# A change to a kernel

A Trainium2 kernel in Tile. Each change is traced through the code before it is run; then its result is given, and at the end why.

## The inputs

From the reference program:

~~~python
D_MODEL = 1024
BATCH = 1
SEQ = 1024
DEPTH = 1
CTX_LEN = 256
GRID_W = 64
N_MIXERS = 3
ALPHA = (2 * DEPTH) ** 0.25
BETA = (8 * DEPTH) ** -0.25
LN_EPS = 1e-6
RMS_EPS = 1e-6
N_MOD = 6
FFN_HIDDEN = -(-8 * D_MODEL // (3 * 256)) * 256
POOL_WINDOWS = (2, 4, 8, 16)
N_POOL_GROUPS = len(POOL_WINDOWS)
POOL_GROUP_DIM = D_MODEL // N_POOL_GROUPS
HGRN_HEAD_DIM = 128
HGRN_HEADS = D_MODEL // HGRN_HEAD_DIM
HGRN_CHUNK = 64
NA_HEAD_DIM = 64
NA_HEADS = D_MODEL // NA_HEAD_DIM
NA_ROWS = 8
NA_COLS = 16
NA_QBLOCK = 16
NA_KBAND = 32
N_POOL_LAYERS = len(range(0, DEPTH, N_MIXERS))
N_HGRN_LAYERS = len(range(1, DEPTH, N_MIXERS))
N_NA_LAYERS = len(range(2, DEPTH, N_MIXERS))
DEPTH_2 = 2
EPS = 1e-6
DA_HEADS = 8
DA_QK_DIM = 64
DA_V_DIM = 2 * DA_QK_DIM
DA_WIDTH = DA_HEADS * DA_V_DIM
Q_BLOCK = 128
ML_HEADS = 4
ML_QK_DIM = 128
ML_V_DIM = 256
ML_WIDTH = ML_HEADS * ML_V_DIM
ML_CHUNK = 128
CONV_WIDTH = 4
SG_GROUPS = 8
SG_CHUNK = 128
SG_WIDTH = 2 * D_MODEL
def setup_inputs(seed=0):
    out = dict(first_inputs(seed))
    for name, value in second_inputs(seed + 1).items():
        if name != "x":
            out[name + "_2"] = value
    return out
def setup_inputs(seed=0):
    import zlib
    import numpy as np
    out = dict(_drawn_inputs(seed))
    spreads = {}
    factors = {'pool_scale': 8.0,
     'l0_b_igate_2': 64.0,
     'l0_conv_b_2': 4.337,
     'l0_lambda_k2_2': 7.049,
     'l1_sg_norm_g_2': 3.525}
    for name, (base, spread) in spreads.items():
        noise = np.random.default_rng([zlib.crc32(name.encode()), seed]).standard_normal(out[name].shape)
        drawn = base * np.exp(spread * noise) if base else spread * noise
        out[name] = __import__('jax').numpy.asarray(drawn.astype(out[name].dtype))
    for name, factor in factors.items():
        out[name] = (out[name] * factor).astype(out[name].dtype)
    return out
~~~

## The kernel

This version passes the check below. Parts that the changes do not touch are left out, as marked.

~~~python
import math
from contextlib import ExitStack
import numpy as np
import concourse.bacc as bacc
import concourse.bass as bass
import concourse.tile as tile
from concourse import mybir
from concourse.bass_utils import run_bass_kernel_spmd
F32 = mybir.dt.float32
F32R = mybir.dt.float32r
BF16 = mybir.dt.bfloat16
AF = mybir.ActivationFunctionType
ALU = mybir.AluOpType
AX = mybir.AxisListType
VEC = {mybir.EngineType.DVE, mybir.EngineType.Activation, mybir.EngineType.Pool}
PSUM = bass.MemoryType.PSUM
DRAM = bass.MemoryType.DRAM
P = 128
S = 1024
D = 1024
KD = D // P
NT = S // P
F = 2816
# ... lines 24 to 30 left out
E_Q, E_K, E_V, E_Z = 0, 1024, 2048, 3072
E_MQ, E_MK, E_MV, E_G, E_MO, E_MZ = 4096, 4608, 5120, 6144, 6152, 7176
C_ID, C_U, NCONST = 0, 128, 256
# ... lines 34 to 45 left out
        lo, hi = w // 2, w - 1 - w // 2
# ... lines 47 to 56 left out
def build(tc, A, out, dbg=None):
# ... lines 58 to 60 left out
    const = es.enter_context(tc.tile_pool(name="const", bufs=1))
    dram = es.enter_context(tc.tile_pool(name="dram", bufs=1, space=DRAM))
    htp = es.enter_context(tc.tile_pool(name="htp", bufs=1))
    wp = es.enter_context(tc.tile_pool(name="wp", bufs=2))
    ps = es.enter_context(tc.tile_pool(name="ps", bufs=2, space=PSUM))
    def dtile(name, shape):
        if name in dbg:
            return dbg[name]
        return dram.tile(shape, F32, name=name, tag=name)
# ... lines 70 to 76 stand in the diff
    acc = [accp_.tile([P, D], F32, name=f"acc{t}", tag=f"acc{t}") for t in range(NT)]
    g2row = accp_.tile([P, D], F32, name="g2row")
    band = wp.tile([P, 4, 512], F32, name="band", tag="wlo")[:, :, 0:384]
# ... lines 80 to 83 left out
    rows = const.tile([P, P], F32, name="rows")
# ... lines 85 to 92 left out
    ident = cst[:, C_ID:C_ID + P]
# ... lines 94 to 102 left out
    junk = const.tile([P, S], BF16, name="junk")
# ... lines 104 to 107 left out
    class HT:
        def __init__(self, name):
            self.hi = [htp.tile([P, KD, 512], F32R, name=f"{name}_hi{h}", tag=f"hi{h}") for h in range(2)]
            self.lo = [htp.tile([P, KD, 512], F32R, name=f"{name}_lo{h}", tag=f"lo{h}") for h in range(2)]
    def alloc_w():
        return [wp.tile([P, KD, 256], F32R, name="w" + n, tag="w" + n) for n in ("hi", "lo")]
    def load_half(srcs, kk):
        raw = wp.tile([P, 4, 256], F32, name="wraw", tag="wraw", bufs=3)
        c0 = 0
        for s in srcs:
            c = s.shape[1]
            nc.sync.dma_start(out=raw[:, :, c0:c0 + c],
                              in_=s[kk * 512:(kk + 1) * 512, :].rearrange("(k p) c -> p k c", p=P))
            c0 += c
        return raw
    def convert_w(w, kk, raw, eng):
# ... lines 124 to 133 stand in the diff
        lo = wp.tile([P, 2, D], F32R, name="wolo", tag="wlo")
        for b in range(2):
            raw = wp.tile([P, D], F32, name="wraw", tag="wraw", bufs=3)
            nc.sync.dma_start(out=raw, in_=src[(2 * j + b) * P:(2 * j + b + 1) * P, :])
            if row is not None:
                nc.gpsimd.tensor_tensor(out=raw, in0=raw, in1=row, op=ALU.mult)
            if scale is None:
                nc.scalar.activation(out=hi[:, b, :], in_=raw, func=AF.Copy)
                nc.vector.tensor_tensor(out=lo[:, b, :], in0=raw, in1=hi[:, b, :].bitcast(F32), op=ALU.subtract)
            else:
                sc = scale(2 * j + b)
                nc.scalar.activation(out=hi[:, b, :], in_=raw, func=AF.Identity, scale=sc)
                nc.vector.scalar_tensor_tensor(out=lo[:, b, :], in0=raw, scalar=sc, in1=hi[:, b, :].bitcast(F32),
                                               op0=ALU.mult, op1=ALU.subtract)
        return hi, lo
    def t_unit(o, w, c0, ht, half, c=P):
        whi, wlo = w
        for k in range(KD):
# ... lines 152 to 158 stand in the diff
        for k in range(KD):
            a, b = ht.hi[h][:, k, ts], ht.lo[h][:, k, ts]
            nc.tensor.matmul(o, lhsT=a, rhs=whi[:, k, :], start=(k == 0), stop=False)
            nc.tensor.matmul(o, lhsT=a, rhs=wlo[:, k, :], start=False, stop=False)
            nc.tensor.matmul(o, lhsT=b, rhs=whi[:, k, :], start=False, stop=(k == KD - 1))
    def n_product(w, ht, evac, order=(0, 1, 2, 3)):
        for pr in order:
            n_pair(w, ht, evac, pr)
    def n_pair(w, ht, evac, pr):
        o = ps.tile([P, 2, 256], F32, name="mm", tag="mm")
# ... lines 169 to 171 left out
    def split_hi(ht, t, src):
        h, ts = t // 4, slice((t % 4) * P, (t % 4 + 1) * P)
        tps = []
        for d in range(2):
            tp = ps.tile([P, 4, P], F32, name="tp", tag="x")
# ... lines 177 to 182 left out
    def split_lo(ht, t, tps):
        h, ts = t // 4, slice((t % 4) * P, (t % 4 + 1) * P)
        for d, tp in enumerate(tps):
            ksl = slice(4 * d, 4 * d + 4)
            nc.vector.tensor_tensor(out=ht.lo[h][:, ksl, ts], in0=tp, in1=ht.hi[h][:, ksl, ts].bitcast(F32),
                                    op=ALU.subtract)
    def mean_square(a):
        ss = const.tile([P, 1], F32, name="ss", bufs=6)
        nc.scalar.activation(out=junk, in_=a, func=AF.Square, accum_out=ss)
        return ss
    def rms_factor(ss):
        nc.vector.tensor_scalar(out=ss, in0=ss, scalar1=1.0 / D, scalar2=EPS, op0=ALU.mult, op1=ALU.add)
        rsqrt(ss, ss)
    def o_unit(o, ops, t):
        n = len(ops)
        for i, (yh, yl, wh, wl) in enumerate(ops):
            for d in range(2):
                ds_ = slice(d * 512, (d + 1) * 512)
                nc.tensor.matmul(o[:, ds_], lhsT=yh(t), rhs=wh[:, ds_], start=(i == 0), stop=False)
# ... lines 202 to 214 stand in the diff
        for j in range(n - 2):
            ys[j], ws[j] = get_y(j), get_w(j)
            for t in range(NT):
                unit((j,), t)
        for j in (n - 2, n - 1):
# ... lines 220 to 230 stand in the diff
        return lambda t: y[:, t * P:(t + 1) * P]
    def bcast(dst, src):
        nc.sync.dma_start(out=dst, in_=src.partition_broadcast(P))
    mw, mb = A["mod_w"][0], A["mod_b"]
# ... lines 235 to 250 left out
        tp = ps.tile([P, 8], F32, name="tp", tag="x")
# ... lines 252 to 254 left out
        tp = ps.tile([P, P], F32, name="tp", tag="x")
# ... lines 256 to 263 left out
    with tc.tile_pool(name="st", bufs=1) as st:
# ... lines 265 to 278 left out
        def add_parts(f, m, k0, k1, c0=0):
# ... lines 280 to 325 left out
        def ln_stats(x, mv):
            bs = const.tile([P, 2, 6], F32, name="bs", bufs=2)
            for i in range(2):
                nc.vector.bn_stats(out=bs[:, i, :], in_=x[:, i * 512:(i + 1) * 512])
            nc.vector.bn_aggr(out=mv, in_=bs)
            nc.vector.tensor_scalar(out=mv[:, 0:1], in0=mv[:, 0:1], scalar1=-1.0, scalar2=None, op0=ALU.mult)
            nc.vector.tensor_scalar(out=mv[:, 1:2], in0=mv[:, 1:2], scalar1=EPS, scalar2=None, op0=ALU.add)
            rsqrt(mv[:, 1:2], mv[:, 1:2])
# ... lines 334 to 341 left out
        def pool_product(t, gs=range(4)):
# ... lines 343 to 376 left out
            o = ps.tile([P, 512], F32, name="mm", tag="mm")
# ... lines 378 to 380 left out
            o = ps.tile([P, 512], F32, name="mm", tag="mm")
# ... lines 382 to 392 left out
        def unit(ws, b, half, prod):
            sg = gate(gate_product(ws, b, half))
            gated(sg, up_product(ws, b, half), half, *prod[b])
# ... lines 396 to 398 left out
                tps[2 * t + d] = o[:, 4 * d:4 * d + 4, :] if t > 4 else ps.tile([P, 4, P], F32, name="tp", tag="x")
# ... lines 400 to 419 left out
        tps, hfs, ys, mv1, shift = {}, {}, {}, {}, {}
# ... lines 421 to 423 left out
        with tc.manual_schedule(engines=VEC | {mybir.EngineType.PE}):
# ... lines 425 to 586 left out
    with tc.tile_pool(name="ff", bufs=1, reuse_waits="tile") as ff:
        w_in, w_out = A["ffn_w_in"][0], A["ffn_w_out"][0]
        nrow = [ff.tile([P, D], F32, name=f"nrow{i}", tag=f"nrow{i}") for i in range(3)]
        NG = NF // 2
        hn_t = HT("hn")
# ... lines 592 to 594 left out
        def get_prod(j):
# ... lines 596 to 609 left out
            else:
                for b in range(2):
                    for half in range(2):
                        unit(ws, b, half, prods)
            if j == 3:
                bcast(nrow[0], A["ln_g"][0, 1:2, :])
                bcast(nrow[1], A["ln_b"][0, 1:2, :])
# ... lines 617 to 641 stand in the diff
    ho = HT("ho")
    even_mixer(tc, locals())
    ht = ho
    odd_mixer(tc, locals())
    es.close()
def even_mixer(tc, L):
    nc = tc.nc
    A, ht, ps, const, dram, cols, ident, identb, maskb, upper = (
        L[n] for n in ("A", "ht", "ps", "const", "dram", "cols", "ident", "identb", "maskb", "upper"))
    load_w, t_unit, n_product, n_pair, rsqrt, bcast, junk, wp = (
        L[n] for n in ("load_w", "t_unit", "n_product", "n_pair", "rsqrt", "bcast", "junk", "wp"))
    load_wo, o_product, by_tile, split_hi, split_lo, mean_square, rms_factor, wog, ho = (
        L[n] for n in ("load_wo", "o_product", "by_tile", "split_hi", "split_lo", "mean_square", "rms_factor", "wog", "ho"))
    y0_d, gt_d, mx_d, x2_d, h1_d = (L[n] for n in ("y0_d", "gt_d", "mx_d", "x2_d", "h1_d"))
    w_in = A["l0_w_in_2"]
    with tc.tile_pool(name="ev", bufs=1, reuse_waits="tile") as ev:
        F5 = [P, 516]
        for tag, n, w_ in (("k0", 8, 516), ("k1", 4, 516), ("q1", 2, 516), ("q0", 2, 516), ("th", 2, 512),
                           ("yn", 2, 512), ("pe0", 2, S), ("aT", 2, S), ("vn0", 1, 514), ("vn1", 1, 514),
                           ("vn2", 1, 514), ("vn3", 1, 514), ("zs0", 1, S), ("zs1", 1, S), ("pe1", 2, S),
                           ("yt", 2, 512), ("ck", 2, 512)):
# ... lines 663 to 681 stand in the diff
        def gate_chain():
            R = 32
            gA, gB = (ev.tile([P, 512], F32, name=f"g{i}", tag="ck", bufs=2) for i in range(2))
            gi = gA[0:R, 0:P]
            gf = gA[0:R, P:2 * P]
# ... lines 687 to 692 stand in the diff
            nc.scalar.activation(out=e1, in_=e1, func=AF.Ln, bias=1.0)
            nc.vector.scalar_tensor_tensor(out=gf, in0=gf, scalar=0.0, in1=e1, op0=ALU.min, op1=ALU.subtract)
            tp = ps.tile([P, R], F32, name="tp", tag="x")
            nc.tensor.transpose(tp, gf, ident[:R, :R])
            lfT = gB[:, 7 * P // 2:7 * P // 2 + R]
            nc.vector.tensor_copy(lfT, tp)
            bc = ps.tile([R, P], F32, name="bc", tag="x")
# ... lines 700 to 748 left out
            tp = ps.tile([P, 3, R], F32, name="tp", tag="x")
# ... lines 750 to 759 left out
        for i in range(2):
            nc.vector.tensor_tensor(out=lp, in0=lv[:, 2 * i, :], in1=lv[:, 2 * i + 1, :], op=ALU.mult)
            nc.vector.tensor_reduce(out=ls[:, i:i + 1], in_=lp, axis=AX.X, op=ALU.add)
        nc.scalar.activation(out=ls[:, 0:2], in_=ls[:, 0:2], func=AF.Exp)
        nc.vector.tensor_tensor(out=ls[:, 2:3], in0=ls[:, 1:2], in1=ls[:, 0:1], op=ALU.subtract)
        nc.vector.tensor_scalar(out=ls[:, 2:3], in0=ls[:, 2:3], scalar1=-LAM_INIT, scalar2=None, op0=ALU.add)
        lps = ps.tile([P, 1], F32, name="lps", tag="x")
        nc.tensor.matmul(lps, lhsT=one, rhs=ls[:, 2:3], start=True, stop=True)
        nlam = const.tile([P, 1], F32, name="nlam")
# ... lines 769 to 775 stand in the diff
                    nc.scalar.activation(out=A_[c][me, :], in_=o[me, :], func=AF.Copy, scale=scale)
                    nc.vector.scalar_tensor_tensor(out=A_[c][ot, :], in0=o[me, :], scalar=scale,
                                                   in1=A_[c][me, :].bitcast(F32), op0=ALU.mult, op1=ALU.subtract)
                    if B_ is not None:
# ... lines 780 to 787 stand in the diff
            ka, kb, qs = [None, None], [None, None], [None, None]
            for n, (is_k, half) in enumerate(order):
                if n == 2 and between is not None:
                    between()
# ... lines 792 to 801 stand in the diff
            zs = [None] * 2
            first = pair == 0
            def ev_v(pr, o):
                vn[pr] = ev.tile([P, 2, 257], F32, name=f"vn{pr}", tag=f"vn{pr}")[:, :, 0:256]
                with tc.high_priority(offset=EARLY if pair == 0 and pr < 2 else 0):
                    nc.scalar.activation(out=vn[pr], in_=o, func=AF.Copy)
            def ev_z(pr, o):
                if zs[pr // 2] is None:
                    zs[pr // 2] = ev.tile([P, 4, 256], F32, name=f"zs{pr // 2}", tag=f"zs{pr // 2}")
                th = ev.tile([P, 2, 256], F32, name="th", tag="th", bufs=2)
                nc.scalar.activation(out=th, in_=o, func=AF.Tanh, scale=0.5)
                nc.vector.scalar_tensor_tensor(out=zs[pr // 2][:, pr % 2 * 2:pr % 2 * 2 + 2, :], in0=th, scalar=1.0,
                                               in1=o, op0=ALU.add, op1=ALU.mult)
# ... lines 815 to 821 stand in the diff
                    def between():
                        wv.append(load_v())
                        for pr in range(2):
                            n_pair(wv[0], ht, ev_v, pr)
                    qs, ka, kb = load_qk(h, ((1, 0), (0, 0), (1, 1), (0, 1)), between)
                    gate_unit(1)
                    for pr in (3, 2):
                        n_pair(wv[0], ht, ev_v, pr)
                else:
                    qs, ka, kb = load_qk(h, ((1, 0), (1, 1), (0, 1), (0, 0)))
                    if hh == 0:
                        n_product(load_v(), ht, ev_v, (3, 2, 1, 0))
                if hh == 0:
                    wz = load_w([w_in[:, E_Z + pair * 256:E_Z + (pair + 1) * 256]])
                    n_product(wz, ht, ev_z, (3, 2, 1, 0))
                s0 = const.tile([P, 2, NT], F32, name="s0", bufs=2)
                for ib in (1, 0):
                    ob = ps.tile([P, 4, P], F32, name="ob", tag="x")
                    for ii in (3, 2, 1, 0):
# ... lines 841 to 844 left out
                        for c in range(2):
                            sp = ps.tile([P, S], F32, name="sp", tag="s")
                            q = qs[ib][c][:, ii * P:(ii + 1) * P]
                            for n0 in range(0, Kp, 512):
                                n1 = min(n0 + 512, Kp)
                                n = n1 - n0
# ... lines 851 to 857 stand in the diff
                            nc.scalar.activation(out=pe[:, :K], in_=sp[:, :K], func=AF.Exp, bias=nm,
                                                 accum_out=s0[:, c, i:i + 1])
                            pr_.append(pe)
                        rr = const.tile([P, 1], F32, name="rr", bufs=4)
# ... lines 862 to 867 left out
                        aT = ev.tile([P, NT, P], F32, name="aT", tag="aT", bufs=2)
                        for j0 in range(0, i + 1, 4):
                            j1 = min(j0 + 4, i + 1)
                            tp = ps.tile([P, 4, P], F32, name="tp", tag="x")
# ... lines 872 to 881 left out
                    nc.vector.reciprocal(out=ri, in_=s0[:, 0, 4 * ib:4 * ib + 4])
                    nc.vector.tensor_tensor(out=ss, in0=ss, in1=ri, op=ALU.mult)
                    nc.vector.tensor_tensor(out=ss, in0=ss, in1=ri, op=ALU.mult)
                    nc.vector.tensor_scalar(out=ss, in0=ss, scalar1=1.0 / P, scalar2=EPS, op0=ALU.mult, op1=ALU.add)
                    rsqrt(fa, ss)
                    nc.vector.tensor_tensor(out=fa, in0=fa, in1=ri, op=ALU.mult)
                    yn = ev.tile([P, 4, P], F32, name="yn", tag="yn", bufs=2)
                    for ii in range(4):
# ... lines 890 to 901 stand in the diff
            yb = []
            for b in range(2):
                r0 = (2 * j + b) * P
                tags = ((("k0", 8),) * 4, (("k1", 4),) * 4 if j % 2 == 0 else (("q1", 2),) * 2 + (("q0", 2),) * 2)[b]
                yh, yl = ([ev.tile(F5, F32R, name="y", tag=tg, bufs=n)[:, 0:512] for tg, n in tags[2 * i:2 * i + 2]]
                          for i in range(2))
                for half in range(2):
                    raw = ev.tile([P, 512], F32, name="yr", tag=("yn", "th")[b], bufs=2)
                    nc.sync.dma_start(out=raw, in_=y0_d[r0:r0 + P, half * 512:(half + 1) * 512])
                    nc.scalar.activation(out=yh[half], in_=raw, func=AF.Copy)
                    nc.vector.tensor_tensor(out=yl[half], in0=raw, in1=yh[half].bitcast(F32), op=ALU.subtract)
                yb.append((by_tile(yh), by_tile(yl)))
            return yb
        def get_w(g):
            return load_wo(A["l0_w_out_2"], g,
                           scale=lambda blk: wog[:, 0:1] if blk < 8 else wog[:, 1 + blk % 2:2 + blk % 2])
        for h in range(4):
            wqk = load_w([w_in[:, E_MQ + h * P:E_MQ + (h + 1) * P], w_in[:, E_MK + h * P:E_MK + (h + 1) * P]])
            qk = [[], []]
            xps = {(i, half): ev.tile(F5, F32, name="xp", tag="k1", bufs=4) for i in range(2) for half in range(2)}
            for half in range(2):
                for i in range(2):
                    blk = i * 4 + h
                    xp = xps[i, half]
# ... lines 926 to 932 stand in the diff
                    cv = ev.tile(F5, F32, name="cv", tag="k0", bufs=8)[:, 0:512]
                    cw = lambda j: cols[:, R_CW + j * 8 + blk:R_CW + j * 8 + blk + 1]
                    nc.vector.tensor_scalar(out=cv, in0=xp[:, 0:512], scalar1=cw(0),
                                            scalar2=cols[:, R_CB + blk:R_CB + blk + 1], op0=ALU.mult, op1=ALU.add)
                    for j in range(1, 4):
                        nc.vector.scalar_tensor_tensor(out=cv, in0=xp[:, j:j + 512], scalar=cw(j), in1=cv,
                                                       op0=ALU.mult, op1=ALU.add)
                    th = ev.tile(F5, F32, name="cth", tag="q1", bufs=2)[:, 0:512]
# ... lines 941 to 970 left out
            og = []
            wo = load_w([w_in[:, E_MO + h * 256:E_MO + (h + 1) * 256]])
            def ev_o(pr, o):
                if pr % 2 == 0:
                    og.append(ev.tile([P, 4, 256], F32, name="og", tag="pe1", bufs=2))
                i = pr % 2 * 2
                nc.scalar.activation(out=og[pr // 2][:, i:i + 2, :], in_=o, func=AF.Tanh, scale=0.5)
            n_product(wo, ht, ev_o)
            zs = []
            wz = load_w([w_in[:, E_MZ + h * 256:E_MZ + (h + 1) * 256]])
            def ev_z(pr, o):
                if pr % 2 == 0:
                    zs.append(ev.tile([P, 4, 256], F32, name="zs", tag=f"zs{pr // 2}"))
                th = ev.tile([P, 2, 256], F32, name="th", tag="th", bufs=2)
# ... lines 985 to 992 stand in the diff
                for i in range(4):
                    c = 4 * g4 + i
                    nc.tensor.matmul(sT[:, i, :], lhsT=kT[c], rhs=qT[c], start=True, stop=True)
                nc.vector.tensor_tensor(out=dm[:, 4 * g4:4 * g4 + 4, :], in0=dm[:, 4 * g4:4 * g4 + 4, :], in1=sT,
                                        op=ALU.mult)
            fb = const.tile([P, 4, NT], F32, name="fb", bufs=2)
            den, ss, rc, fa = (fb[:, n, :] for n in range(4))
            C = None
            for c in range(NT):
# ... lines 1002 to 1007 left out
                if c < NT - 1:
                    tp = ps.tile([P, P], F32, name="tp", tag="x")
                    nc.tensor.transpose(tp, kT[c], ident)
                    ck = ev.tile([P, 512], F32, name="ck", tag="ck", bufs=2)
# ... lines 1012 to 1016 left out
                    else:
                        nc.vector.scalar_tensor_tensor(out=Cn, in0=C, scalar=dec[:, hc:hc + 1], in1=o[:, 512:769],
                                                       op0=ALU.mult, op1=ALU.add)
                    C = Cn
                nc.vector.tensor_copy(den[:, c:c + 1], o[:, 256:257])
# ... lines 1022 to 1027 stand in the diff
            nc.vector.tensor_tensor(out=ss, in0=ss, in1=rc, op=ALU.mult)
            nc.vector.tensor_tensor(out=ss, in0=ss, in1=rc, op=ALU.mult)
            nc.vector.tensor_scalar(out=ss, in0=ss, scalar1=0.25 / 256, scalar2=EPS, op0=ALU.mult, op1=ALU.add)
            rsqrt(fa, ss)
            nc.vector.scalar_tensor_tensor(out=fa, in0=fa, scalar=0.5, in1=rc, op0=ALU.mult, op1=ALU.mult)
# ... lines 1033 to 1055 stand in the diff
            ress[t] = [ev.tile([P, 514], F32, name="res", tag=f"vn{t % 2 * 2 + d}")[:, 0:512] for d in range(2)]
            for d in range(2):
                nc.sync.dma_start(out=ress[t][d], in_=x2_d[t * P:(t + 1) * P, halves[d]])
            sss[t] = mean_square(a)
            for d in range(2):
                (nc.gpsimd, nc.vector)[d].tensor_tensor(out=a[:, halves[d]], in0=a[:, halves[d]], in1=pg[d], op=ALU.mult)
        def residual(t):
            a = acc[t]
            for d in range(2):
                nc.vector.scalar_tensor_tensor(out=a[:, halves[d]], in0=a[:, halves[d]], scalar=sss[t], in1=ress[t][d],
                                               op0=ALU.mult, op1=ALU.add)
            nc.sync.dma_start(out=h1_d[t * P:(t + 1) * P, :], in_=a)
            sss[t] = mean_square(a)
        def gain(t):
            for d in range(2):
                nc.vector.scalar_tensor_tensor(out=ress[t][d], in0=acc[t][:, halves[d]], scalar=sss[t], in1=ng[d],
# ... lines 1072 to 1080 stand in the diff
        L[n] for n in ("A", "ht", "htp", "ps", "const", "cols", "ident", "upper"))
    load_w, load_wo, t_unit, n_pair, o_product, by_tile, rsqrt, bcast, junk, mean_square, rms_factor = (
        L[n] for n in ("load_w", "load_wo", "t_unit", "n_pair", "o_product", "by_tile", "rsqrt", "bcast", "junk",
                       "mean_square", "rms_factor"))
    h1_d, out = L["h1_d"], L["out"]
    w_in = A["l1_w_in_2"]
    with tc.tile_pool(name="od", bufs=1, reuse_waits="tile") as od:
        vn = [od.tile([P, NT, 256], F32, name=f"v{b}", tag=f"v{b}") for b in range(8)]
        sv = od.tile([P, NT, 8], F32, name="sv")
        def ev_v(b):
            def f(pr, o):
# ... lines 1092 to 1094 left out
                for i in range(2):
                    nc.scalar.activation(out=junk[:, 0:256], in_=dst[:, i, :], func=AF.Square,
                                         accum_out=sv[:, 2 * pr + i, b:b + 1])
# ... lines 1098 to 1104 left out
        ws = od.tile([P, 8, P], F32, name="ws", tag="r0")
        nc.sync.dma_start(out=ws, in_=A["l1_w_spatial_2"].rearrange("g t s -> t g s"))
        for g4 in range(2):
            tp = ps.tile([P, 4, P], F32, name="tp", tag="x")
# ... lines 1109 to 1122 left out
        ys = []
# ... lines 1124 to 1131 left out
                    o = ps.tile([P, 512], F32, name="mm", tag="mm")
# ... lines 1133 to 1135 left out
                    o = ps.tile([P, 512], F32, name="mm", tag="mm")
# ... lines 1137 to 1153 left out
        acc = [acc2[t // 4][:, t % 4, :] for t in range(NT)]
        halves = [slice(d * 512, (d + 1) * 512) for d in range(2)]
        pg = [od.tile([P, 512], F32, name="pg", tag="u", bufs=2) for d in range(2)]
        for d in range(2):
            bcast(pg[d], A["l1_post_g_2"].rearrange("(o d) -> o d", o=1)[:, halves[d]])
        def get_y(j):
            yb = []
            for b in range(2):
                yh, yl = yy[j % 2][:, 2 * b, :], yy[j % 2][:, 2 * b + 1, :]
                for d in halves:
                    nc.scalar.activation(out=yh[:, d], in_=ys[j][:, b, d], func=AF.Copy)
                    nc.vector.tensor_tensor(out=yl[:, d], in0=ys[j][:, b, d], in1=yh[:, d].bitcast(F32), op=ALU.subtract)
                yb.append((by_tile(yh), by_tile(yl)))
            return yb
        ress, sss = {}, {}
# ... lines 1169 to 1188 left out
def kernel(**inputs):
# ... lines 1190 to 1200 left out
    aps["cst"] = nc.dram_tensor("in_cst", cst.shape, F32, kind="ExternalInput").ap()
# ... lines 1202 to 1206 left out
~~~

## The check

Each version is built for the chip and then run in the instruction-level simulator with its race detector on. The run must end, and the outputs must be finite and agree with the reference within bounds. A version can fail by a data race, a semaphore race, a deadlock, NaN or inf, wrong values, a read of memory that it has not written, or a refusal by the build. The simulator fills memory that was never written with NaN and refuses most reads of bytes that still belong to an earlier tile. Tile gives a tile its slot at its first write; tiles of one tag take their slots in the order in which the code first writes them, while other ready work may be reordered; a deadlock over slots is found when the kernel is built.

## Change 1, to the kernel above

~~~diff
--- before.py
+++ after.py
@@ -70,7 +70,7 @@
     x2_d = dtile("x2_d", [S, D])
     h1_d = dtile("h1_d", [S, D])
     y0_d = dtile("y0_d", [2048, S])
-    gt_d = dtile("gt_d", [8, S])
+    gt_d = dtile("gt_d", [16, S])
     mx_d = dtile("mx_d", [32, P])
     accp = es.enter_context(ExitStack())
     accp_ = accp.enter_context(tc.tile_pool(name="accp", bufs=1, side="right"))
@@ -124,10 +124,10 @@
         hi, lo = (q[:, kk * 4:kk * 4 + 4, :] for q in w)
         nc.scalar.activation(out=hi, in_=raw, func=AF.Copy)
         eng.tensor_tensor(out=lo, in0=raw, in1=hi.bitcast(F32), op=ALU.subtract)
-    def load_w(srcs):
+    def load_w(srcs, engs=(nc.vector, nc.vector)):
         w = alloc_w()
         for kk in range(2):
-            convert_w(w, kk, load_half(srcs, kk), nc.vector)
+            convert_w(w, kk, load_half(srcs, kk), engs[kk])
         return w
     def load_wo(src, j, scale=None, row=None):
         hi = wp.tile([P, 2, D], F32R, name="wohi", tag="whi")
@@ -152,7 +152,8 @@
             a, b = whi[:, k, c0:c0 + c], wlo[:, k, c0:c0 + c]
             nc.tensor.matmul(o, lhsT=a, rhs=ht.hi[half][:, k, :], start=(k == 0), stop=False)
             nc.tensor.matmul(o, lhsT=a, rhs=ht.lo[half][:, k, :], start=False, stop=False)
-            nc.tensor.matmul(o, lhsT=b, rhs=ht.hi[half][:, k, :], start=False, stop=(k == KD - 1))
+            last = nc.tensor.matmul(o, lhsT=b, rhs=ht.hi[half][:, k, :], start=False, stop=(k == KD - 1))
+        return last
     def n_unit(o, w, ht, t):
         whi, wlo = w
         h, ts = t // 4, slice((t % 4) * P, (t % 4 + 1) * P)
@@ -202,13 +203,18 @@
                 nc.tensor.matmul(o[:, ds_], lhsT=yh(t), rhs=wl[:, ds_], start=False, stop=False)
             for d in range(2):
                 ds_ = slice(d * 512, (d + 1) * 512)
-                nc.tensor.matmul(o[:, ds_], lhsT=yl(t), rhs=wh[:, ds_], start=False, stop=(i == n - 1))
-    def o_product(n, get_y, get_w, acc, first, tail):
+                last = nc.tensor.matmul(o[:, ds_], lhsT=yl(t), rhs=wh[:, ds_], start=False, stop=(i == n - 1))
+        return last
+    def o_product(n, get_y, get_w, acc, first, tail, after=None, engines=VEC, last_add=None, drain=()):
         ys, ws = {}, {}
         def unit(gs, t):
             o = ps.tile([P, D], F32, name="op", tag="s")
-            o_unit(o, [(*ys[g][b], ws[g][0][:, b, :], ws[g][1][:, b, :]) for g in gs for b in range(2)], t)
-            if first and 0 in gs:
+            last = o_unit(o, [(*ys[g][b], ws[g][0][:, b, :], ws[g][1][:, b, :]) for g in gs for b in range(2)], t)
+            if after is not None:
+                after(last)
+            if last_add is not None and n - 1 in gs:
+                last_add(t, o)
+            elif first and 0 in gs:
                 nc.scalar.activation(out=acc[t], in_=o, func=AF.Copy)
             else:
                 nc.vector.tensor_tensor(out=acc[t], in0=acc[t], in1=o, op=ALU.add)
@@ -220,11 +226,13 @@
             ys[j] = get_y(j)
         for j in (n - 2, n - 1):
             ws[j] = get_w(j)
-        with tc.manual_schedule(engines=VEC):
-            for r in range(NT + max(lag for _, lag in tail)):
+        with tc.manual_schedule(engines=engines):
+            for r in range(NT - 1 if drain else NT + max(lag for _, lag in tail)):
                 for stage, lag in tail:
                     if 0 <= r - lag < NT:
                         unit((n - 2, n - 1), r) if stage is None else stage(r - lag)
+            for stage, t in drain:
+                unit((n - 2, n - 1), t) if stage is None else stage(t)
     def by_tile(y):
         if isinstance(y, list):
             return lambda t: y[t // 4][:, t % 4 * P:(t % 4 + 1) * P]
@@ -617,25 +625,44 @@
                 bcast(nrow[2], A["l0_pre_g_2"].rearrange("(o d) -> o d", o=1))
             return [(by_tile(ph), by_tile(pl)) for ph, pl in prods]
         mvs, sss, hns, tps = {}, {}, {}, {}
-        def stats(t):
+        def add_sum(t, o):
             mvs[t] = const.tile([P, 2], F32, name="mv", bufs=4)
-            ln_stats(acc[t], mvs[t])
+            nc.vector.scalar_tensor_tensor(out=acc[t], in0=acc[t], scalar=1.0, in1=o, op0=ALU.mult, op1=ALU.add,
+                                           accum_out=mvs[t][:, 0:1])
+        def centre(t):
+            m, v = mvs[t][:, 0:1], mvs[t][:, 1:2]
+            nc.vector.tensor_scalar(out=m, in0=m, scalar1=-1.0 / D, scalar2=None, op0=ALU.mult)
+            nc.scalar.activation(out=junk, in_=acc[t], func=AF.Square, bias=m, accum_out=v)
+        def deviation(t):
+            rms_factor(mvs[t][:, 1:2])
         def normalize(t):
             ln_apply(acc[t], mvs[t])
         def affine(t):
             a = acc[t]
             nc.vector.tensor_tensor(out=a, in0=a, in1=nrow[0], op=ALU.mult)
-            nc.gpsimd.tensor_tensor(out=a, in0=a, in1=nrow[1], op=ALU.add)
+        def shift(t):
+            a = acc[t]
+            (nc.vector if t == NT - 1 else nc.gpsimd).tensor_tensor(out=a, in0=a, in1=nrow[1], op=ALU.add)
             nc.sync.dma_start(out=x2_d[t * P:(t + 1) * P, :], in_=a)
-            sss[t] = mean_square(a)
+        def square(t):
+            sss[t] = mean_square(acc[t])
         def gain(t):
             hns[t] = ff.tile([P, D], F32, name="hn", tag="hn", bufs=1)
             nc.vector.scalar_tensor_tensor(out=hns[t], in0=acc[t], scalar=sss[t], in1=nrow[2],
                                            op0=ALU.mult, op1=ALU.mult)
+        def turn(t):
             tps[t] = split_hi(hn_t, t, hns[t])
+        def low(t):
+            split_lo(hn_t, t, tps[t])
+        def factor(t):
+            rms_factor(sss[t])
         o_product(NG, get_prod, lambda g: load_wo(w_out, g, row=g2row), acc, False,
-                  ((None, 0), (stats, 0), (lambda t: split_lo(hn_t, t, tps[t]), 2), (lambda t: rms_factor(sss[t]), 1),
-                   (normalize, 0), (gain, 1), (affine, 0)))
+                  ((None, 0), (turn, 3), (centre, 0), (low, 3), (deviation, 0), (square, 2), (normalize, 0), (affine, 1),
+                   (factor, 2), (shift, 1), (gain, 2)),
+                  engines=VEC | {mybir.EngineType.PE}, last_add=add_sum, drain=((None, 7), (turn, 4), (centre, 7), (low, 4), (deviation, 7), (square, 5), (normalize, 7), (affine, 6),
+                         (factor, 5), (shift, 6), (gain, 5), (affine, 7), (shift, 7), (turn, 5), (square, 7), (low, 5),
+                         (factor, 7), (square, 6), (gain, 7), (turn, 7), (factor, 6), (low, 7), (gain, 6), (turn, 6),
+                         (low, 6)))
         ht = hn_t
     ppx.close()
     accp.close()
@@ -663,19 +690,22 @@
             ev.tile([P, w_], F32, name="first_" + tag, tag=tag, bufs=n)
         gw = const.tile([P, KD, 8], F32, name="gw")
         nc.sync.dma_start(out=gw, in_=w_in[:, E_G:E_G + 8].rearrange("(k p) c -> p k c", p=P))
-        gwh = const.tile([P, KD, 8], F32R, name="gwh")
-        gwl = const.tile([P, KD, 8], F32R, name="gwl")
+        gwp = const.tile([P, KD, 16], F32R, name="gwp")
+        gwh, gwl = gwp[:, :, 0:8], gwp[:, :, 8:16]
         nc.vector.tensor_copy(gwh, gw)
         nc.vector.tensor_tensor(out=gwl, in0=gw, in1=gwh.bitcast(F32), op=ALU.subtract)
-        gb = const.tile([8, 1], F32, name="gb")
+        gb = const.tile([16, 1], F32, name="gb")
+        nc.vector.memset(gb, 0.0)
         nc.sync.dma_start(out=gb[0:4, :], in_=A["l0_b_igate_2"].rearrange("(h o) -> h o", o=1))
         nc.sync.dma_start(out=gb[4:8, :], in_=A["l0_b_fgate_2"].rearrange("(h o) -> h o", o=1))
         def gate_unit(half):
-            gts = ev.tile(F5, F32, name="gts", tag="q0", bufs=2)[0:8, 0:512]
+            gts = ev.tile(F5, F32, name="gts", tag="q0", bufs=2)[0:16, 0:512]
             o = ps.tile([P, 512], F32, name="mm", tag="mm")
-            t_unit(o[0:8, :], (gwh, gwl), 0, ht, half, c=8)
+            for k in range(KD):
+                nc.tensor.matmul(o[0:16, :], lhsT=gwp[:, k, :], rhs=ht.hi[half][:, k, :], start=(k == 0), stop=False)
+                nc.tensor.matmul(o[0:8, :], lhsT=gwh[:, k, :], rhs=ht.lo[half][:, k, :], start=False, stop=(k == KD - 1))
             with tc.high_priority(offset=EARLY):
-                nc.vector.tensor_scalar(out=gts, in0=o[0:8, :], scalar1=gb, scalar2=None, op0=ALU.add)
+                nc.vector.tensor_scalar(out=gts, in0=o[0:16, :], scalar1=gb, scalar2=None, op0=ALU.add)
             nc.gpsimd.dma_start(out=gt_d[:, half * 512:(half + 1) * 512], in_=gts)
         one = const.tile([1, P], F32, name="one")
         nc.vector.memset(one, 1.0)
@@ -687,6 +717,11 @@
             gr = gt_d.rearrange("g (c l) -> (g c) l", l=P)
             nc.gpsimd.dma_start(out=gi, in_=gr[0:32, :])
             nc.gpsimd.dma_start(out=gf, in_=gr[32:64, :])
+            gi2, gf2 = gB[0:R, 0:P], gB[0:R, P:2 * P]
+            nc.gpsimd.dma_start(out=gi2, in_=gr[64:96, :])
+            nc.gpsimd.dma_start(out=gf2, in_=gr[96:128, :])
+            nc.vector.tensor_tensor(out=gi, in0=gi, in1=gi2, op=ALU.add)
+            nc.vector.tensor_tensor(out=gf, in0=gf, in1=gf2, op=ALU.add)
             e1 = gA[0:R, 5 * P // 2:7 * P // 2]
             nc.vector.scalar_tensor_tensor(out=e1, in0=gf, scalar=-1.0, in1=gf, op0=ALU.mult, op1=ALU.min)
             nc.scalar.activation(out=e1, in_=e1, func=AF.Exp)
@@ -769,7 +804,7 @@
         nc.vector.tensor_copy(nlam, lps)
         def qk_unit(w, c0, half, scale, A_, B_, early):
             o = ps.tile([P, 512], F32, name="mm", tag="mm")
-            t_unit(o, w, c0, ht, half)
+            last = t_unit(o, w, c0, ht, half)
             with tc.high_priority(offset=EARLY if early else 0):
                 for c in range(2):
                     me, ot = slice(c * 64, c * 64 + 64), slice(64 - c * 64, 128 - c * 64)
@@ -780,8 +815,15 @@
                         nc.scalar.activation(out=B_[c][ot, :], in_=o[me, :], func=AF.Copy, scale=scale)
                         nc.vector.scalar_tensor_tensor(out=B_[c][me, :], in0=o[me, :], scalar=scale,
                                                        in1=A_[c][me, :].bitcast(F32), op0=ALU.mult, op1=ALU.subtract)
+            return last
+        late = []
+        def run_late(ins, n=4):
+            with tc.issue_after(ins.ins if hasattr(ins, "ins") else ins):
+                while late and n > 0:
+                    late.pop(0)()
+                    n -= 1
         def load_qk(h, order, between=None):
-            w = load_w([w_in[:, E_Q + h * P:E_Q + (h + 1) * P], w_in[:, E_K + h * P:E_K + (h + 1) * P]])
+            w = load_w([w_in[:, E_Q + h * P:E_Q + (h + 1) * P], w_in[:, E_K + h * P:E_K + (h + 1) * P]], (nc.vector, nc.gpsimd) if h == 0 else (nc.vector, nc.vector))
             def tiles(n, half, bufs):
                 return [ev.tile(F5, F32R, name=f"{n}{c}{half}", tag=f"{n[0]}{half}", bufs=bufs)[:, 0:512]
                         for c in range(2)]
@@ -792,10 +834,12 @@
                 if is_k:
                     ka[half] = tiles("ka", half, (8, 4)[half])
                     kb[half] = tiles("kb", half, (8, 4)[half])
-                    qk_unit(w, P, half, 1.0, ka[half], kb[half], h == 0 and half == 0)
+                    last = qk_unit(w, P, half, 1.0, ka[half], kb[half], h == 0 and half == 0)
                 else:
                     qs[half] = tiles("qs", half, 2)
-                    qk_unit(w, 0, half, 0.125, qs[half], None, h == 0 and half == 0)
+                    last = qk_unit(w, 0, half, 0.125, qs[half], None, h == 0 and half == 0)
+                if n == 0:
+                    run_late(last)
             return qs, ka, kb
         for pair in range(4):
             vn = [None] * 4
@@ -815,7 +859,7 @@
             for hh in range(2):
                 h = 2 * pair + hh
                 if hh == 0:
-                    load_v = lambda: load_w([w_in[:, E_V + pair * 256:E_V + (pair + 1) * 256]])
+                    load_v = lambda: load_w([w_in[:, E_V + pair * 256:E_V + (pair + 1) * 256]], (nc.gpsimd, nc.gpsimd) if first else (nc.vector, nc.vector))
                 if first and hh == 0:
                     gate_unit(0)
                     wv = []
@@ -851,7 +895,9 @@
                                 nc.tensor.matmul(sp[:, n0:n1], lhsT=q, rhs=ka[n0 // 512][c][:, :n], start=True, stop=False)
                                 if n0 <= i * P < n1:
                                     nc.tensor.matmul(sp[:, i * P:K], lhsT=identb, rhs=maskb, start=False, stop=False)
-                                nc.tensor.matmul(sp[:, n0:n1], lhsT=q, rhs=kb[n0 // 512][c][:, :n], start=False, stop=True)
+                                last = nc.tensor.matmul(sp[:, n0:n1], lhsT=q, rhs=kb[n0 // 512][c][:, :n], start=False, stop=True)
+                            if ib == 0 and ii == 2 and c == 1:
+                                run_late(last)
                             nm = const.tile([P, 1], F32, name="nm", bufs=4)
                             nc.vector.tensor_reduce(out=nm, in_=sp[:, :K], axis=AX.X, op=ALU.max, negate=True)
                             pe = ev.tile([P, S], F32, name=f"pe{c}", tag=f"pe{c}", bufs=2)
@@ -890,12 +936,14 @@
                         t = 4 * ib + ii
                         nc.vector.scalar_tensor_tensor(out=yn[:, ii, :], in0=ob[:, ii, :], scalar=fa[:, ii:ii + 1],
                                                        in1=zs[ib][:, ii, hh * P:(hh + 1) * P], op0=ALU.mult, op1=ALU.mult)
-                    tp = ps.tile([P, 4, P], F32, name="tp", tag="x")
-                    for ii in range(4):
-                        nc.tensor.transpose(tp[:, ii, :], yn[:, ii, :], ident)
-                    yt = ev.tile([P, 512], F32, name="yt", tag="yt", bufs=2)
-                    nc.scalar.activation(out=yt, in_=tp, func=AF.Copy)
-                    nc.scalar.dma_start(out=y0_d[h * P:(h + 1) * P, ib * 512:(ib + 1) * 512], in_=yt)
+                    def transposed(yn=yn, h=h, ib=ib):
+                        tp = ps.tile([P, 4, P], F32, name="tp", tag="x")
+                        for ii in range(4):
+                            nc.tensor.transpose(tp[:, ii, :], yn[:, ii, :], ident)
+                        yt = ev.tile([P, 512], F32, name="yt", tag="yt", bufs=2)
+                        nc.scalar.activation(out=yt, in_=tp, func=AF.Copy)
+                        nc.scalar.dma_start(out=y0_d[h * P:(h + 1) * P, ib * 512:(ib + 1) * 512], in_=yt)
+                    late.append(transposed)
             if pair == 1:
                 dec, mpb, acol, wcol, ecol = gate_chain()
         def get_y(j):
@@ -926,7 +974,8 @@
                     if half == 0:
                         nc.vector.memset(xp[:, 0:3], 0.0)
                     o = ps.tile([P, 512], F32, name="mm", tag="mm")
-                    t_unit(o, wqk, i * P, ht, half)
+                    last = t_unit(o, wqk, i * P, ht, half)
+                    run_late(last, (0, 1, 2, 1)[2 * half + i])
                     nc.scalar.activation(out=xp[:, 3:515], in_=o, func=AF.Copy)
                     if half == 0:
                         nc.vector.tensor_copy(xps[i, 1][:, 0:3], o[:, 509:512])
@@ -985,8 +1034,9 @@
                 nc.scalar.activation(out=th, in_=o, func=AF.Tanh, scale=0.5)
                 nc.vector.scalar_tensor_tensor(out=zs[pr // 2][:, pr % 2 * 2:pr % 2 * 2 + 2, :], in0=th, scalar=1.0,
                                                in1=o, op0=ALU.add, op1=ALU.mult)
-            n_product(wz, ht, ev_z)
-            if h == 3:
+            if h < 3:
+                n_product(wz, ht, ev_z)
+            else:
                 y_0, w_0 = get_y(0), get_w(0)
             for g4 in range(2):
                 sT = ps.tile([P, 4, P], F32, name="sT", tag="x")
@@ -1022,6 +1072,8 @@
                 nc.vector.scalar_tensor_tensor(out=og[c // 4][:, c % 4, :], in0=og[c // 4][:, c % 4, :], scalar=1.0, in1=o[:, 0:256],
                                                op0=ALU.add, op1=ALU.mult)
                 nc.scalar.activation(out=junk[:, 0:256], in_=og[c // 4][:, c % 4, :], func=AF.Square, accum_out=ss[:, c:c + 1])
+            if h == 3:
+                n_product(wz, ht, ev_z)
             nc.vector.scalar_tensor_tensor(out=rc, in0=den, scalar=-1.0, in1=den, op0=ALU.mult, op1=ALU.max)
             nc.vector.tensor_tensor(out=rc, in0=rc, in1=ecol[:, h * 8:(h + 1) * 8], op=ALU.max)
             nc.vector.reciprocal(out=rc, in_=rc)
@@ -1033,23 +1085,31 @@
             for c in range(NT):
                 nc.vector.scalar_tensor_tensor(out=og[c // 4][:, c % 4, :], in0=og[c // 4][:, c % 4, :], scalar=fa[:, c:c + 1],
                                                in1=zs[c // 4][:, c % 4, :], op0=ALU.mult, op1=ALU.mult)
+            def transposed(og, h, e, g4):
+                tp = ps.tile([P, 4, P], F32, name="tp", tag="x")
+                for i in range(4):
+                    nc.tensor.transpose(tp[:, i, :], og[g4][:, i, e * P:(e + 1) * P], ident)
+                yt = ev.tile([P, 512], F32, name="yt", tag="yt", bufs=2)
+                nc.scalar.activation(out=yt, in_=tp, func=AF.Copy)
+                r0 = 1024 + h * 256 + e * P
+                nc.scalar.dma_start(out=y0_d[r0:r0 + P, g4 * 512:(g4 + 1) * 512], in_=yt)
             for e in range(2):
                 for g4 in range(2):
-                    tp = ps.tile([P, 4, P], F32, name="tp", tag="x")
-                    for i in range(4):
-                        nc.tensor.transpose(tp[:, i, :], og[g4][:, i, e * P:(e + 1) * P], ident)
-                    yt = ev.tile([P, 512], F32, name="yt", tag="yt", bufs=2)
-                    nc.scalar.activation(out=yt, in_=tp, func=AF.Copy)
-                    r0 = 1024 + h * 256 + e * P
-                    nc.scalar.dma_start(out=y0_d[r0:r0 + P, g4 * 512:(g4 + 1) * 512], in_=yt)
-        acc = [ev.tile([P, D], F32, name=f"o{t}", tag=tg, bufs=n) for t, (tg, n) in enumerate(
-            (("pe0", 2), ("aT", 2), ("pe0", 2), ("aT", 2), ("zs0", 1), ("zs1", 1), ("pe1", 2), ("pe1", 2)))]
+                    late.append(lambda og=og, h=h, e=e, g4=g4: transposed(og, h, e, g4))
+        class Acc(dict):
+            def __missing__(self, t):
+                tg, n = (("pe0", 2), ("aT", 2), ("pe0", 2), ("aT", 2), ("zs0", 1), ("zs1", 1), ("pe1", 2), ("pe1", 2))[t]
+                self[t] = ev.tile([P, D], F32, name=f"o{t}", tag=tg, bufs=n)
+                return self[t]
+        acc = Acc()
         halves = [slice(d * 512, (d + 1) * 512) for d in range(2)]
-        pg = [ev.tile([P, 512], F32, name="pg", tag="yt", bufs=2) for d in range(2)]
-        ng = [ev.tile([P, 512], F32, name="ng", tag="ck", bufs=2) for d in range(2)]
-        for d in range(2):
-            bcast(pg[d], A["l0_post_g_2"].rearrange("(o d) -> o d", o=1)[:, halves[d]])
-            bcast(ng[d], A["l1_pre_g_2"].rearrange("(o d) -> o d", o=1)[:, halves[d]])
+        pg, ng = [], []
+        def gains():
+            for d in range(2):
+                pg.append(ev.tile([P, 512], F32, name="pg", tag="yt", bufs=2))
+                ng.append(ev.tile([P, 512], F32, name="ng", tag="ck", bufs=2))
+                bcast(pg[d], A["l0_post_g_2"].rearrange("(o d) -> o d", o=1)[:, halves[d]])
+                bcast(ng[d], A["l1_pre_g_2"].rearrange("(o d) -> o d", o=1)[:, halves[d]])
         ress, sss, tps = {}, {}, {}
         def post_gain(t):
             a = acc[t]
@@ -1072,9 +1132,14 @@
                                                op0=ALU.mult, op1=ALU.mult)
             tps[t] = split_hi(ho, t, ress[t])
         factor = lambda t: rms_factor(sss[t])
-        o_product(8, lambda j: get_y(j) if j else y_0, lambda g: get_w(g) if g else w_0, acc, True,
+        turns = iter([0, 1, 1, 1, 1] + [0] * 64)
+        def operand(j):
+            if j == 1:
+                gains()
+            return get_y(j) if j else y_0
+        o_product(8, operand, lambda g: get_w(g) if g else w_0, acc, True,
                   ((None, 0), (factor, 1), (post_gain, 0), (lambda t: split_lo(ho, t, tps[t]), 2), (factor, 0),
-                   (gain, 1), (residual, 0)))
+                   (gain, 1), (residual, 0)), lambda last: run_late(last, next(turns)))
 def odd_mixer(tc, L):
     nc = tc.nc
     A, ht, htp, ps, const, cols, ident, upper = (
~~~

### Trace

1. The hunks, in order.
- `gt_d` goes from 8 to 16 DRAM rows.
- `load_w` takes an engine per half.
- `t_unit` and `o_unit` return their last matmul.
- `o_product` gains `after`, `engines`, `last_add`, `drain`. PSUM tag "s".
- FFN tail: statistics by `accum_out`, new stages, explicit drain. Tags hn (1), x (2), mv (4), ss (6).
- Gates: `gwp` [P,8,16], `gb` [16,1], 16 PSUM rows; `gate_chain` adds two halves through `gB` (tag ck).
- `late`/`run_late`: output transposes deferred. Tags yn, yt, pe1, PSUM x.
- Head 3 of the second mixer: the z product moves after the chunk loop. Tags whi/wlo, th, zs.
- `Acc` makes accumulators lazily; `pg`/`ng` move into `gains()`.

2. Engines in `load_w`. `eng.tensor_tensor(out=lo, in0=raw, in1=hi.bitcast(F32)...)` now runs on GpSimd for the second half of head 0 and for the first V. All three operands are `wp` tiles in SBUF. Of memory spaces the Trainium skill forbids GpSimd only PSUM, so on that count this is legal.

3. Gate matmuls. At k=0 `o[0:16, :]` with `start` clears the bank's bits in quadrant 0 and writes 16 rows. Then `o[0:8, :]` without `start` adds gwh·lo on rows 0 to 7. At k=1..7 both add. The suspicion: does the 8-row matmul disturb rows 8 to 15? The Trainium skill's PSUM page says bits are per quadrant and column and a write leaves unnamed partitions' data alone; the bits are already set, so the next 16-row matmul adds correctly. No matmul on rows 8 to 15 has `stop=True`, but on hardware, the same page says, `last_mm` has no observable effect. Rows 0 to 7 hold gwh·(hi+lo), rows 8 to 15 gwl·hi: the old three terms.

4. Gate bytes. `gwh` and `gwl` are both written before any matmul reads `gwp`, and jointly cover its 16 columns. `nc.vector.memset(gb, 0.0)` precedes the two bias DMAs to rows 0 to 7, a tracked overwrite; rows 8 to 15 stay 0, so the bias is added once. `gr` has 16·8=128 rows: 0:32 is igate, 32:64 fgate, 64:96 and 96:128 their gwl parts. `gi2`, `gf2` fill `gB[0:32, 0:256]` fully before the adds; `lfT` sits at columns 448 to 479. Left-out uses of `gB` follow in program order and Tile orders them against the adds.

5. FFN statistics. `add_sum` gives acc+o and its row sum in column 0, with one PSUM tensor input (`o`). `centre` scales by -1/1024, giving -mean, then `Square` with `bias=m` sums (x-mean)² into column 1. `rms_factor` does /1024, +1e-6, rsqrt. The old `ln_stats` left the same pair, -mean and the inverse deviation, so `ln_apply` receives what it did. `junk` is bf16, but ScalarE's accumulator adds the fp32 results. That a VectorE `accum_out` with `op1=ALU.add` means a sum is taken from the call's form; the Trainium skill does not detail it.

6. FFN order, by hand. The loop runs r=0..6.
- r=0: add, centre, deviation, normalize of tile 0.
- r=3: product 3, turn 0, centre 3, low 0, deviation 3, square 1, normalize 3, affine 2, factor 1, shift 2, gain 1.
- r=6: turn 3, low 3, square 4, affine 5, factor 4, shift 5, gain 4.

After it, turn and low have done 0..3; square, factor, gain 0..4; affine and shift 0..5; lag-0 stages 0..6. The drain supplies turn/low 4, 5, 7, 6, square/factor/gain 5, 7, 6, affine/shift 6, 7 and lag-0 stages of 7. Nothing is missing or doubled.

7. Could the single `hn` slot lock, now that PE is in the manual order too? In each round `turn(r-3)` precedes `gain(r-2)`. In the drain: turn 4, gain 5, turn 5, gain 7, turn 7, gain 6, turn 6. Each `gain` finds the previous holder already read. Tag x: each `turn` takes both slots and its `low` comes before the next `turn`. No other x tile lies in the block. Drain producers: shift 6 precedes square 6, shift 7 precedes square 7, and factor 7 precedes gain 7. Each stage comes after what it needs, so following this order cannot form a cycle.

8. Deferred attention transposes. For head 0, ib=1 appends one closure; at ib=0, ii=2, c=1 `run_late` pops it; ib=0 appends another, popped at head 1's first `qk_unit`. Never more than one is pending, and `yn=yn, h=h, ib=ib` bind values. `yn` has two slots: the pending one is popped before a third is written. In PSUM at ib=0, ii=2, `ob` holds one x slot from ii=3 onward; the deferred `tp` takes the other and is released by the `yt` copy before the next `tp`. The `issue_after` edge runs from these transposes to a score or projection matmul already traced, which needs nothing from them. After head 7 one closure is left. `gate_chain` runs with one pending, but the visible tiles there use ck and x; its middle is left out.

9. Second mixer. Pops per head are 0, 1, 2, 1, four in all. Head 0 pops the attention leftover and then appends 4; heads 1, 2, 3 each pop 4 and append 4. The pops come in the convolution loop, before `ev_o` allocates new `og` under pe1 (2 slots), so the previous head's `og` is read first. Head 3 leaves 4, and `turns` gives 0,1,1,1,1 at t=0..4 of j=0: all four go.

10. Are `y0_d` rows written before they are read? `get_y(0)` reads rows 0 to 255, heads 0 and 1, long written. `get_y(3)` reads rows 768 to 1023; head 7's last piece was popped in mixer head 0. `get_y(7)` reads rows 1792 to 2047, written by the four pops inside j=0; `get_y(7)` is called after the j=5 units. Tracing order therefore gives Tile write-then-read on DRAM.

11. `Acc` and pe1. If all eight accumulators were taken at once, acc[6] would precede head 3's transposes. `__missing__` creates each at `acc[t]` in `unit((0,), t)`, and `after(last)` runs first. The `og` readers end at t=4, while acc[6] and acc[7] are first written at t=6, 7. acc[4], acc[5] use zs0, zs1, last read by the scaling loop before `o_product`. Slot order is sound.

12. `gains()` runs at `operand(1)`, after the last four `yt` uses, so `pg` takes yt slots in code order; `ng` takes ck after the last chunk. `post_gain` reads `pg` only in the tail.

13. Head 3's moved z product. `wz` is loaded, then `get_w(0)` takes the other whi/wlo slot, the one `wo` frees after `n_product(wo...)`. `get_w(1)` needs `wz`'s slot, freed by the moved product traced before `o_product`. th: two `yr` raws from `get_y(0)`, converted at once, then `ev_z` tiles. `zs` is filled before the scaling loop reads it. No cycle.

14. Weighing. No fault was found. The riskiest access is acc[6]/acc[7] over head 3's `og` in pe1; `turns = iter([0, 1, 1, 1, 1] + [0] * 64)` with lazy `Acc` closes it. Residual doubt lies in the VectorE `accum_out`, and in left-out lines that could meet a pending `yn`. The forecast is a pass.

Verdict before the run: it passes the check (chance of passing: 88 in 100).

### Result

The version passed the check.

## Why change 1 passed

A near version deadlocked:

~~~text
DeadlockException: Deadlock detected!
Tile yr_15057 (needed by I-15058, InstDMACopy from kernel.py::927) is waiting for a slot of tag 'yn' of pool 'ev' (bufs=2); all of that tag's slots are held by yr_14721, yr_14725.
Tile vn3_13309 (needed by I-13310, InstMemset from kernel.py::986) is waiting for a slot of tag 'vn3' (without tag= or offset=, a tile's tag is its name) of pool 'ev' (bufs=1); all of that tag's slots are held by vn3_12336.
Tile dm_14042 (needed by I-14046, InstActivation from kernel.py::975) is waiting for a slot of tag 'aT' of pool 'ev' (bufs=2); all of that tag's slots are held by dm_12096, dm_13069.
[cut]
~~~

From that version to this one (the hunks that bear on the fault; 13 others are left out):

~~~diff
--- before.py
+++ after.py
@@ -945,5 +976,5 @@
                     o = ps.tile([P, 512], F32, name="mm", tag="mm")
                     last = t_unit(o, wqk, i * P, ht, half)
-                    run_late(last, (0, 1, 1, 1)[2 * half + i])
+                    run_late(last, (0, 1, 2, 1)[2 * half + i])
                     nc.scalar.activation(out=xp[:, 3:515], in_=o, func=AF.Copy)
                     if half == 0:
@@ -1063,12 +1097,18 @@
                 for g4 in range(2):
                     late.append(lambda og=og, h=h, e=e, g4=g4: transposed(og, h, e, g4))
-        acc = [ev.tile([P, D], F32, name=f"o{t}", tag=tg, bufs=n) for t, (tg, n) in enumerate(
-            (("pe0", 2), ("aT", 2), ("pe0", 2), ("aT", 2), ("zs0", 1), ("zs1", 1), ("pe1", 2), ("pe1", 2)))]
+        class Acc(dict):
+            def __missing__(self, t):
+                tg, n = (("pe0", 2), ("aT", 2), ("pe0", 2), ("aT", 2), ("zs0", 1), ("zs1", 1), ("pe1", 2), ("pe1", 2))[t]
+                self[t] = ev.tile([P, D], F32, name=f"o{t}", tag=tg, bufs=n)
+                return self[t]
+        acc = Acc()
         halves = [slice(d * 512, (d + 1) * 512) for d in range(2)]
-        pg = [ev.tile([P, 512], F32, name="pg", tag="yt", bufs=2) for d in range(2)]
-        ng = [ev.tile([P, 512], F32, name="ng", tag="ck", bufs=2) for d in range(2)]
-        for d in range(2):
-            bcast(pg[d], A["l0_post_g_2"].rearrange("(o d) -> o d", o=1)[:, halves[d]])
-            bcast(ng[d], A["l1_pre_g_2"].rearrange("(o d) -> o d", o=1)[:, halves[d]])
+        pg, ng = [], []
+        def gains():
+            for d in range(2):
+                pg.append(ev.tile([P, 512], F32, name="pg", tag="yt", bufs=2))
+                ng.append(ev.tile([P, 512], F32, name="ng", tag="ck", bufs=2))
+                bcast(pg[d], A["l0_post_g_2"].rearrange("(o d) -> o d", o=1)[:, halves[d]])
+                bcast(ng[d], A["l1_pre_g_2"].rearrange("(o d) -> o d", o=1)[:, halves[d]])
         ress, sss, tps = {}, {}, {}
         def post_gain(t):
@@ -1093,7 +1133,12 @@
             tps[t] = split_hi(ho, t, ress[t])
         factor = lambda t: rms_factor(sss[t])
-        o_product(8, lambda j: get_y(j) if j else y_0, lambda g: get_w(g) if g else w_0, acc, True,
+        turns = iter([0, 1, 1, 1, 1] + [0] * 64)
+        def operand(j):
+            if j == 1:
+                gains()
+            return get_y(j) if j else y_0
+        o_product(8, operand, lambda g: get_w(g) if g else w_0, acc, True,
                   ((None, 0), (factor, 1), (post_gain, 0), (lambda t: split_lo(ho, t, tps[t]), 2), (factor, 0),
-                   (gain, 1), (residual, 0)), lambda last: run_late(last, 1))
+                   (gain, 1), (residual, 0)), lambda last: run_late(last, next(turns)))
 def odd_mixer(tc, L):
     nc = tc.nc
~~~

The tightest place is tag `pe1`, two slots, holding each mixer head's two `og` tiles. Two rules decide: a slot passes on only after the old tile's last reader, and, as the check states, tiles of one tag are first written in code order.

Here `run_late(last, (0, 1, 2, 1)[2 * half + i])` pops up to four closures per head, so all four closures that transpose one head's `og` are traced before `ev_o` writes the next head's.

The near version popped `(0, 1, 1, 1)`, three. In head 1 the closure for e=1, g4=1 stayed pending and still had to read head 0's `og[1]`; head 1's second `og` waits for that slot. The closure comes behind a head 2 `t_unit` matmul, which needs an `mm` PSUM slot, and both are held by the two blocked evacuations (pr 2 and 3) into that `og`: a cycle.

The message is cut and names `yn`, `vn3` and `aT`, not `pe1`. Its `dm_12096`, `dm_13069` and `dm_14042` are 973 apart, likely heads 1, 2 and 3, so head 1 never finishes.

Its backlog would grow to 4, 5, 6, 7, and `bcast(pg[d]...)` would claim both `yt` slots before seven pending `yt` tiles. That second lock is likely and not isolated by a run; `gains()` at j=1, after four pops at t=1..4, removes it.

On a chip. No chip run of this version is shown, and a pass in the simulator leaves that open.

The trace in hindsight. Step 9 decided it: four pops per head, all before `ev_o` allocates `og`; step 12 closed the `yt` order. Step 11 is false in "If all eight accumulators were taken at once, acc[6] would precede head 3's transposes": the near version's list calls `ev.tile` eight times at once, yet slots come at first write, so acc[6] is still claimed at t=6. Step 14 therefore credits "lazy Acc" wrongly; the pop counts and `turns` do that work. Steps 4 and 8 leaned on left-out lines of `gate_chain`, and step 5 on a guess about `accum_out` as a sum; the pass settles these for the checker.

To carry over. When readers of a tile are queued and run later, count queue pops against pushes per trip, and check that every queued reader is traced before the first write of the tile that needs its tile's slot.
